# A change to a kernel

A Trainium2 kernel in Tile. Each change is traced through the code before it is run; then its result is given, and at the end why.

## The inputs

From the reference program:

~~~python
D_MODEL = 1024
BATCH = 1
SEQ = 2048
DEPTH = 1
HEAD_DIM = 64
D_MIX = D_MODEL
D_ATTN = D_MIX // 2
D_SGU = D_MIX - D_ATTN
N_ATTN_HEADS = D_ATTN // HEAD_DIM
N_SGU_GROUPS = D_SGU // HEAD_DIM
SGU_GROUP_DIM = D_SGU // N_SGU_GROUPS
D_IN_PROJ = 3 * D_ATTN + 2 * D_SGU
DILATED_BRANCHES = ((128, 1), (512, 4), (2048, 16))
SGU_CHUNK = 128
D_FF = 4 * D_MODEL
N_REL_BUCKETS = 32
REL_MAX_DISTANCE = 1024
RMS_EPS = 1e-6
LN_EPS = 1e-5
NEG_INF = -1e30
kernel_name = "hymba_dilated_attn_gmlp_sandwich"
_drawn_inputs = setup_inputs
def setup_inputs(seed: int = 0) -> dict:
    key = jax.random.key(seed)
    ks = jax.random.split(key, 16)
    f32 = jnp.float32
    def nrm(k, shape, scale):
        return jax.random.normal(k, shape, f32) * scale
    def gain(k, shape):
        return 1.0 + 0.05 * jax.random.normal(k, shape, f32)
    return {
        "x": jax.random.normal(ks[0], (BATCH, SEQ, D_MODEL), f32),
        "g_pre_mix": gain(ks[1], (DEPTH, D_MODEL)),
        "w_in": nrm(ks[2], (DEPTH, D_MODEL, D_IN_PROJ), D_MODEL ** -0.5),
        "sgu_ln_g": gain(ks[3], (DEPTH, D_SGU)),
        "sgu_ln_b": nrm(ks[4], (DEPTH, D_SGU), 0.02),
        "sgu_w": nrm(ks[5], (DEPTH, N_SGU_GROUPS, SGU_CHUNK, SGU_CHUNK), SGU_CHUNK ** -0.5),
        "sgu_b": gain(ks[6], (DEPTH, N_SGU_GROUPS, SGU_CHUNK)),
        "w_out": nrm(ks[7], (DEPTH, D_MIX, D_MODEL), D_MIX ** -0.5),
        "g_post_mix": gain(ks[8], (DEPTH, D_MODEL)),
        "g_pre_ffn": gain(ks[9], (DEPTH, D_MODEL)),
        "w_ff1": nrm(ks[10], (DEPTH, D_MODEL, D_FF), D_MODEL ** -0.5),
        "w_ff2": nrm(ks[11], (DEPTH, D_FF, D_MODEL), D_FF ** -0.5),
        "g_post_ffn": gain(ks[12], (DEPTH, D_MODEL)),
        "rel_bias": nrm(ks[13], (N_REL_BUCKETS, N_ATTN_HEADS), 0.5),
    }
def setup_inputs(seed=0):
    import zlib
    import numpy as np
    out = dict(_drawn_inputs(seed))
    spreads = {}
    factors = {'sgu_ln_b': 5.746}
    for name, (base, spread) in spreads.items():
        noise = np.random.default_rng([zlib.crc32(name.encode()), seed]).standard_normal(out[name].shape)
        drawn = base * np.exp(spread * noise) if base else spread * noise
        out[name] = __import__('jax').numpy.asarray(drawn.astype(out[name].dtype))
    for name, factor in factors.items():
        out[name] = (out[name] * factor).astype(out[name].dtype)
    return out
~~~

## The kernel

This version passes the check below. Parts that the changes do not touch are left out, as marked.

~~~python
import math
from contextlib import ExitStack
import concourse.bass as bass
import concourse.tile as tile
from concourse import mybir
from concourse.masks import make_identity
from concourse._compat import with_exitstack
F32 = mybir.dt.float32
F32R = mybir.dt.float32r
BF16 = mybir.dt.bfloat16
AF = mybir.ActivationFunctionType
ALU = mybir.AluOpType
PSUM = bass.MemoryType.PSUM
DRAM = bass.MemoryType.DRAM
P = 128
S = 2048
D = 1024
NH = 8
DH = 64
FF = 4096
# ... lines 21 to 23 left out
VPAD = 256
# ... lines 25 to 38 left out
def f32(ap):
    return ap.bitcast(F32)
def split_sbuf(nc, src, hi, lo, scale=None):
    if scale is not None:
        nc.scalar.activation(hi, src, AF.Copy, scale=scale)
        nc.vector.scalar_tensor_tensor(lo, src, scale, f32(hi), ALU.mult, ALU.subtract)
        return
    nc.scalar.copy(hi, src)
    nc.vector.tensor_tensor(lo, src, f32(hi), ALU.subtract)
def piece(nc, c, src, scale=None):
    raw = c.rp.tile([P, 512], F32, name="wraw", tag="wraw", bufs=c.nraw)
    nc.sync.dma_start(raw, src)
    wh = c.wp.tile([P, 512], F32R, name="wh", tag="wh")
    wl = c.wp.tile([P, 512], F32R, name="wl", tag="wl")
    split_sbuf(nc, raw, wh, wl, scale)
    return wh, wl
def split_psum(nc, ps, hi, lo, scale=None):
    if scale is None:
        nc.scalar.copy(hi, ps)
        nc.vector.tensor_tensor(lo, ps, f32(hi), ALU.subtract)
    else:
        nc.scalar.activation(hi, ps, AF.Copy, scale=scale)
        nc.vector.scalar_tensor_tensor(lo, ps, scale, f32(hi), ALU.mult, ALU.subtract)
# ... lines 62 to 65 left out
def rstd_pow(nc, out, ms, eps, c):
    nc.gpsimd.tensor_scalar(out, ms, eps, None, ALU.add)
# ... lines 68 to 72 left out
def bias_tables(tc, c, a, oh, pool, psum):
    nc = tc.nc
    rb = pool.tile([33, NH], F32, name="rb", tag="rb", bufs=1)
    nc.gpsimd.memset(rb, 1.0)
    nc.sync.dma_start(rb[0:32, :], a["rel_bias"])
    for br in range(3):
        sl = slice(br * 384, (br + 1) * 384)
        ohs = pool.tile([33, 384], F32, name="ohs", tag="ohs", bufs=1)
        nc.sync.dma_start(ohs, oh[:, sl])
        tabs = pool.tile([NH, 384], F32, name="tabs", tag="tabs", bufs=1)
        t = psum.tile([P, 512], F32, name="tb", tag="tp")
        nc.tensor.matmul(t[0:NH, 0:384], lhsT=rb, rhs=ohs, start=True, stop=True)
        nc.vector.tensor_copy(tabs, t[0:NH, 0:384])
        nc.sync.dma_start(c.tab[:, sl], tabs)
    for h in range(NH):
        nc.sync.dma_start(c.bt[h][:, 0:3 * 384], c.tab[h:h + 1].partition_broadcast(P))
def fload(nc, c, src):
    raw = c.fk.tile([P, 4, P], F32, name="fr", tag="fr")
    nc.sync.dma_start(raw, src)
    return raw
def fsplit(nc, c, raw):
    hi = c.fk.tile([P, 4, P], F32R, name="xh", tag="xh", bufs=2)
    lo = c.fk.tile([P, 4, P], F32R, name="xl", tag="xl", bufs=2)
# ... lines 96 to 110 stand in the diff
        hp = ctx.enter_context(tc.tile_pool(name="s1h", bufs=2))
        wk = ctx.enter_context(tc.tile_pool(name="s1k", bufs=2))
        sm = ctx.enter_context(tc.tile_pool(name="s1s", bufs=4))
        pm = ctx.enter_context(tc.tile_pool(name="s1p", bufs=6, space=PSUM))
        pt = ctx.enter_context(tc.tile_pool(name="s1t", bufs=2, space=PSUM))
        c.rp, c.nraw = wk, 6
        zctx = ExitStack()
        zp = zctx.enter_context(tc.tile_pool(name="s1z", bufs=2, side="right"))
        x2 = a["x"][0]
        def new_h():
# ... lines 121 to 123 left out
        def prep(h, blk, i):
            hh, hl = h
            r0 = blk * 512 + i * P
            xt = wk.tile([P, D], F32, name="xt", tag="xt", bufs=4)
            nc.sync.dma_start(xt, x2[r0:r0 + P, :])
            jk = wk.tile([P, D], BF16, name="jk", tag="jk", bufs=1)
            ms = sm.tile([P, 1], F32, name="ms", tag="ms")
            nc.scalar.activation(jk, xt, AF.Square, scale=1.0 / 32.0, accum_out=ms)
            rs = sm.tile([P, 1], F32, name="rs", tag="rs")
            rstd_pow(nc, rs, ms, RMS_EPS, c)
            if blk < 2:
                nc.vector.tensor_scalar(xt, xt, rs, None, ALU.mult)
            else:
                nc.scalar.activation(xt, xt, AF.Copy, scale=rs)
            ht = wk.tile([P, 8, P], F32, name="ht", tag="ht")
            ts = slice(i * P, (i + 1) * P)
            for j in range(2):
# ... lines 141 to 144 left out
                split_psum(nc, t.rearrange("p (k t) -> p k t", k=4), hh[:, 4 * j:4 * j + 4, ts], hl[:, 4 * j:4 * j + 4, ts])
            nc.gpsimd.tensor_tensor(ht, f32(hh[:, :, ts]), f32(hl[:, :, ts]), ALU.add)
            nc.scalar.dma_start(c.hd[4 * blk + i], ht)
        def prep_all(blk):
            h = new_h()
            for i in range(4):
                prep(h, blk, i)
            return h
        win = a["w_in"][0]
        def wpiece(col0, kc):
            return piece(nc, c, win[kc * P:(kc + 1) * P, col0:col0 + 512], scale=c.gmix[:, kc:kc + 1])
# ... lines 156 to 159 left out
        def chan_major(ws, h):
            hh, hl = h
            bs = banks()
            for kc in range(8):
                wh, wl = ws[kc]
                for m in range(4):
                    cs = slice(m * P, (m + 1) * P)
                    mm3(nc, bs[m], wh[:, cs], wl[:, cs], hh[:, kc, :], hl[:, kc, :], kc == 0, kc == 7)
            return bs
        def tok_major(ws, h, by_tile=False):
            hh, hl = h
            bs = banks()
            order = [(kc, m) for kc in range(8) for m in range(4)]
            if by_tile:
                order.sort(key=lambda x: x[1])
            for kc, m in order:
                ts = slice(m * P, (m + 1) * P)
                mm3(nc, bs[m], hh[:, kc, ts], hl[:, kc, ts], *ws[kc], kc == 0, kc == 7)
            return bs
        def do_v(ws, h, blk, by_tile=False):
            for m, b in enumerate(tok_major(ws, h, by_tile)):
                vt = wk.tile([P, NH, 2 * DH], F32R, name="vt", tag="vt", bufs=3)
# ... lines 182 to 196 stand in the diff
            for m, b in enumerate(tok_major(ws, h)):
                z = zp.tile([P, 512], F32, name="z", tag="z")
                nc.scalar.activation(z, b, AF.Gelu_apprx_tanh)
                st = sm.tile([P, nc.vector.BN_STATS_DIM], F32, name="st", tag="st")
                nc.vector.bn_stats(st, z)
                mv = sm.tile([P, nc.vector.BN_AGGR_DIM], F32, name="mv", tag="mv")
                nc.vector.bn_aggr(mv, st)
                rs = sm.tile([P, 1], F32, name="rs2", tag="rs2")
                rstd_pow(nc, rs, mv[:, 1:2], LN_EPS, c)
                nc.vector.tensor_scalar(z, z, mv[:, 0:1], rs, ALU.subtract, ALU.mult)
                nc.vector.tensor_tensor(z, z, lng, ALU.mult)
                nc.vector.tensor_tensor(z, z, lnb, ALU.add)
                split_sbuf(nc, z, vh[:, m, :], vl[:, m, :])
            return vh, vl
        def do_sgu(v, blk):
            vh, vl = v
            u = zp.tile([P, 4, 512], F32, name="u", tag="u", bufs=1)
            for j in range(4):
                ps = pm.tile([P, 512], F32, name="sg", tag="mm")
                for e in range(2):
                    g = 2 * j + e
                    sl = slice(g * DH, (g + 1) * DH)
                    o = ps[:, e * 256:(e + 1) * 256]
                    mm3(nc, o, wsh[:, g, :], wsl[:, g, :], vh[:, :, sl], vl[:, :, sl], True, True)
                for e in range(2):
                    g = 2 * j + e
                    sl = slice(g * DH, (g + 1) * DH)
                    o = ps[:, e * 256:(e + 1) * 256]
                    ov = o.rearrange("p (n c) -> p n c", n=4)
                    nc.scalar.activation(u[:, :, sl], ov, AF.Identity, bias=bT[:, g:g + 1])
            nc.sync.dma_start(c.sd[4 * blk:4 * blk + 4].rearrange("n p c -> p n c"), u)
# ... lines 228 to 230 left out
        def consts():
            wr = wk.tile([P, 8, P], F32, name="wr", tag="xt", bufs=4)
            nc.sync.dma_start(wr, a["sgu_w"][0].rearrange("g t s -> t g s"))
            for j in range(2):
# ... lines 235 to 237 left out
                split_psum(nc, t, wsh[:, 4 * j:4 * j + 4, :].rearrange("p a b -> p (a b)"),
                           wsl[:, 4 * j:4 * j + 4, :].rearrange("p a b -> p (a b)"))
            br = wk.tile([8, P], F32, name="br", tag="br", bufs=1)
            nc.sync.dma_start(br, a["sgu_b"][0])
            t = pt.tile([P, 512], F32, name="tpb", tag="tp")
            nc.tensor.transpose(t[:, 0:8], br, c.ident[0:8, 0:8])
            nc.vector.tensor_copy(bT, t[:, 0:8])
        def gates(ws, hs, b0, w_next, between=None):
            v = do_zv(ws, hs[0])
            if between:
                between()
# ... lines 249 to 255 stand in the diff
        w = []
        for i in range(4):
            prep(hs[0], 0, i)
            if i < 2:
                w += [wpiece(1024, kc) for kc in range(i * 4, (i + 1) * 4)]
        do_v(w, hs[0], 0, True)
        for i in range(4):
            prep(hs[1], 1, i)
        wz = wload(2048)
        do_v(w, hs[1], 1)
        lng = bcast_row(nc, zp, a["sgu_ln_g"][0:1], 512, "lng")
        lnb = bcast_row(nc, zp, a["sgu_ln_b"][0:1], 512, "lnb")
        bias_tables(tc, c, a, oh, zp, pt)
# ... lines 269 to 290 stand in the diff
        c.qk = c.fctx.enter_context(tc.tile_pool(name="s2q", bufs=2, side="right"))
        c.fk = c.fctx.enter_context(tc.tile_pool(name="s2fk", bufs=2, side="right"))
# ... lines 293 to 309 stand in the diff
        ctx.enter_context(c.fctx)
        fk = c.fk
        c.rp, c.nraw = fk, 2
        ps_s = ctx.enter_context(tc.tile_pool(name="s2ps", bufs=2, space=PSUM))
        ps_t = ctx.enter_context(tc.tile_pool(name="s2pt", bufs=3, space=PSUM))
        ps_o = ctx.enter_context(tc.tile_pool(name="s2po", bufs=1, space=PSUM))
        ps_f = ctx.enter_context(tc.tile_pool(name="s2pf", bufs=2, space=PSUM))
        dr = ctx.enter_context(tc.tile_pool(name="s2d", bufs=2, space=DRAM))
# ... lines 318 to 329 stand in the diff
            r = f(*args)
            pe = next((i for i in reversed(ins[:at]) if str(i.engine).split(".")[-1] == "PE"), None)
            if pe is not None:
                for i in ins[at:]:
                    if "DMA" in type(i).__name__:
                        tc.add_manual_dep(i, pe.name,
                                          mybir.DependencyInfo(mybir.DependencyClass.Sync, mybir.DependencyReason.DATA),
                                          reason="pace")
# ... lines 338 to 362 stand in the diff
                nc.sync.dma_start(f32(v[:, 0:17, :]), f32(vh[VPAD - 64:VPAD + S + 64].rearrange("(c p) d -> p c d", p=P)))
            elif br == 1:
                v = o.v[br] = v.rearrange("p (r c) d -> p r c d", r=4)
                v4 = vh.rearrange("(l r) d -> l r d", r=4)
                for k in range(5):
                    nc.sync.dma_start(f32(v[:, :, k, :]), f32(v4[P * k:P * k + P]))
# ... lines 369 to 380 stand in the diff
            if br == 2:
                return 0, P, 0
            nb = 16 if br == 0 else 4
            j = i % nb
            lo, hi = (64 if j == 0 else 0), (192 if j == nb - 1 else 256)
            return lo, hi, P * j - 64
        def blocks(g, w2):
            br, k = 2 - g // 4, g % 4
            if br < 2:
                return [(br, 4 * k + 2 * w2 + e, 256 * e, 256) for e in range(2)]
            return [(br, 4 * k + e, P * e, P) for e in range(4)]
        def halves(g):
            return 2 if g >= 4 else 1
        def scores(o, g, w2):
# ... lines 395 to 409 stand in the diff
            p = o.p[g, w2] = pp.tile([P, 512], F32, name="p", tag="p")
            for br, i, at, lo, hi, so in o.s.pop((g, w2)):
                cc = col(br, i)
                if lo:
# ... lines 414 to 420 stand in the diff
            st = sm.tile([16, P], F32, name="st" + tag, tag="st")
            x2 = dr.tile([S], F32, name="x2" + tag, tag="x2" + tag)
            nc.sync.dma_start(x2.rearrange("(j p r) -> p j r", j=4, r=4),
                              src[:, 1, :].rearrange("p (j r) -> p j r", r=4))
            nc.tensor.transpose(t[0:16, 0:P], src[:, 0, :], c.ident)
            nc.vector.tensor_copy(st, t[0:16, 0:P])
            x1 = dr.tile([S], F32, name="x1" + tag, tag="x1" + tag)
            q[0].dma_start(x1.rearrange("(t p) -> t p", p=P), st)
            q[1].dma_start(y[:, 1, :], x2.rearrange("(p c) -> p c", c=16))
            q[1].dma_start(y[:, 0, :], x1.rearrange("(p c) -> p c", c=16))
        def exchange(o):
            y = sm.tile([P, 2, 16], F32, name="y", tag="y")
            to_positions(o.nm, y, "a")
            yield
            o.m = sm.tile([P, 3, 16], F32, name="m", tag="m")
            mm = o.m[:, 2, :]
            nc.vector.tensor_tensor(mm, y[:, 0, :], y[:, 1, :], ALU.min)
            nc.vector.tensor_tensor(mm, mm, o.nm[:, 2, :], ALU.min)
            zt = sm.tile([16, P], F32, name="zt", tag="zt")
            z = dr.tile([S], F32, name="z", tag="z")
            nc.sync.dma_start(z.rearrange("(p c) -> p c", c=16), mm)
            nc.sync.dma_start(o.m[:, 1, :].rearrange("p (j r) -> p j r", r=4),
                              z.rearrange("(j p r) -> p j r", j=4, r=4))
            nc.sync.dma_start(zt, z.rearrange("(t p) -> t p", p=P))
            yield
            t = ps_s.tile([P, 512], F32, name="tz", tag="s")
            nc.tensor.transpose(t[:, 0:16], zt, c.ident[0:16, 0:16])
            nc.vector.tensor_copy(o.m[:, 0, :], t[:, 0:16])
        def denominators(o):
            y = sm.tile([P, 2, 16], F32, name="yd", tag="yd")
            last = o.h == NH - 1
            to_positions(o.dn, y, "b", (nc.scalar, nc.sync) if last else (nc.sync, nc.sync))
            yield
            d = sm.tile([P, 16], F32, name="d", tag="d")
            nc.vector.tensor_tensor(d, y[:, 0, :], y[:, 1, :], ALU.add)
            nc.vector.tensor_tensor(d, d, o.dn[:, 2, :], ALU.add)
            nc.vector.reciprocal(d, d)
            nc.sync.dma_start(c.rd[o.h].rearrange("(p c) -> p c", c=16), d)
        def exps(o, g, w2):
            p = o.p[g, w2]
            for br, i, at, wd in blocks(g, w2):
                lo, hi, _ = window(br, i)
                cc = col(br, i)
                nc.scalar.activation(p[:, at + lo:at + hi], p[:, at + lo:at + hi], AF.Exp, bias=o.m[:, br, cc:cc + 1],
                                     scale=-1.0, accum_out=o.dn[:, br, cc:cc + 1])
        def transposes(o, g, w2):
# ... lines 467 to 471 left out
            for w in range(4):
                sl = slice(w * P, (w + 1) * P)
                nc.tensor.transpose(ps[:, sl], p[:, sl], c.ident)
            o.s[g, w2, "t"] = ps
        def upper(o, g, w2):
# ... lines 477 to 480 left out
        def values(o, g):
            br, k = 2 - g // 4, g % 4
            if g == 0:
                o.acc = wk.tile([P, S], F32, name="acc", tag="acc", bufs=1)
            th, tl = o.t.pop(g)
            ops = o.s[g, "o"] = ps_o.tile([P, 512], F32, name="o", tag="o")
            if br < 2:
                v = o.v[br]
                todo = []
                for ch in (1, 3, 2, 0, 4):
                    vc = v[:, 4 * k + ch, :] if br == 0 else v[:, k, ch, :]
                    todo.append((vc, slice(max(0, 256 * ch - P), min(1024, 256 * ch + P)),
                                 slice(max(0, P * (ch - 1)), min(512, P * (ch + 1)))))
            else:
                todo = [(o.v[br][:, 4 * k + w, :], slice(w * P, (w + 1) * P), slice(w * P, (w + 1) * P))
                        for w in range(4)]
            for z, (vc, sl, so) in enumerate(todo):
                nc.tensor.matmul(ops[:, so], lhsT=vc, rhs=tl[:, sl], start=z == 0, stop=False)
                nc.tensor.matmul(ops[:, so], lhsT=vc, rhs=th[:, sl], start=False, stop=z == len(todo) - 1)
        def gather(o, g):
            br, k = 2 - g // 4, g % 4
            ops = o.s.pop((g, "o"))
            if br == 2:
                av = o.acc.rearrange("p (l r) -> p r l", r=16)[:, 4 * k:4 * k + 4, :]
                nc.scalar.copy(av, ops.rearrange("p (r l) -> p r l", r=4))
            elif br == 1:
                av = o.acc.rearrange("p (l r) -> p r l", r=4)[:, k, :]
# ... lines 508 to 521 stand in the diff
            return piece(nc, c, a["w_out"][0][row:row + P, n * 512:(n + 1) * 512])
        def gate():
            ws, c.wo = c.wu, []
            units, nxt, raw = c.unit + [c.sgd[0], c.sgd[1]], c.xs, c.raw
            def tail(i, u, s):
                nc.scalar.activation(u, u, AF.Tanh, scale=math.sqrt(2.0 / math.pi))
                nc.vector.scalar_tensor_tensor(u, u, 1.0, s, ALU.add, ALU.mult)
                yield 0
                t = ps_f.tile([P, 512], F32, name="ft", tag="f")
                for j in range(4):
                    nc.tensor.transpose(t[:, j * P:(j + 1) * P], u[:, j * P:(j + 1) * P], c.ident)
# ... lines 533 to 538 left out
            for i in range(16):
                ps = ps_f.tile([P, 512], F32, name="f", tag="f")
                for hf in range(2):
                    xh, xl = nxt
                    for k in range(4):
# ... lines 544 to 548 left out
                        if k == FS and raw is not None:
# ... lines 550 to 557 left out
                            s = fk.tile([P, 512], F32, name="fs", tag="fs", bufs=1)
                            nc.sync.dma_start(s, c.sd[i])
                u = fk.tile([P, 512], F32, name="fu", tag="fu", bufs=1)
                nc.scalar.activation(u, ps, AF.Square, scale=math.sqrt(0.044715))
                nc.vector.scalar_tensor_tensor(u, u, 1.0, ps, ALU.add, ALU.mult)
# ... lines 563 to 565 left out
            for i in range(16):
                xh, xl = nxt
                for n in range(2):
                    ps = ps_f.tile([P, 512], F32, name="f2", tag="f")
                    for k in range(4):
# ... lines 571 to 576 left out
                        if n == 0 and k == FS and raw is not None:
# ... lines 578 to 584 left out
                    nc.sync.dma_start(c.part[i * P:(i + 1) * P, n * 512:(n + 1) * 512], ot)
        NG = 12
        STEPS = NH * NG + NG + LEAD + 2
        heads = {}
        fill = gate()
        PRE, POST = 8 * 1000.0, 4 * 1000.0
        FT = 16 * (24 * 213 + 4 * 107) + 16 * 24 * 213
        done = [0.0]
        def filler(upto):
            while done[0] < upto * FT:
                t = next(fill, None)
                if t is None:
                    return
                done[0] += t
        jobs = {}
        def later(at, gen, gaps):
            k = 0
            parts = gen
            def run():
                nonlocal k
                if next(parts, 0) is None:
                    k += 1
# ... lines 607 to 615 stand in the diff
            cost[s_] += 860
            cost[s_ + NG + LEAD + 1] += 436 * halves(g)
            cost[s_ + NG + LEAD + 2] += 1080 if g >= 4 else 860
        lo_, hi_ = 0.0, 20000.0
        for _ in range(50):
            mid = (lo_ + hi_) / 2
            lo_, hi_ = (mid, hi_) if sum(max(0.0, mid - x) for x in cost) < FT - PRE - POST else (lo_, mid)
# ... lines 623 to 629 stand in the diff
            sa, sb, st, sv = step, step - NG - LEAD, step - NG - LEAD - 1, step - NG - LEAD - 2
# ... lines 631 to 641 stand in the diff
                    paced(loadv, heads[x // NG], br)
            if 0 <= sb < NH * NG:
                hb, gb = divmod(sb, NG)
            if 0 <= st < NH * NG:
                ht, gt = divmod(st, NG)
            if 0 <= sv < NH * NG:
                hv, gv = divmod(sv, NG)
            frac = lambda q: (plan[step] + q * (plan[step + 1] - plan[step])) / FT
            A = lambda f, w2: ga >= 0 and w2 < halves(ga) and f(heads[ha], ga, w2)
            B = lambda f, w2: gb >= 0 and w2 < halves(gb) and f(heads[hb], gb, w2)
            T = lambda f, w2: gt >= 0 and w2 < halves(gt) and f(heads[ht], gt, w2)
            B(exps, 0)
            A(scores, 0)
            A(maxima, 0)
            filler(frac(FR[0]))
            T(transposes, 0)
            T(upper, 0)
            filler(frac(FR[1]))
            B(exps, 1)
            if gv >= 0:
                values(heads[hv], gv)
                gather(heads[hv], gv)
            if gb == NG - 1:
                later(2 * step + (2 if hb == NH - 1 else 4), denominators(heads[hb]), (DG,))
            T(lower, 0)
            for run in jobs.pop(2 * step, []):
                run()
            A(scores, 1)
            A(maxima, 1)
            filler(frac(FR[2]))
            if ga == NG - 1:
                later(2 * step + 2, exchange(heads[ha]), (XG, ZG))
            T(transposes, 1)
            T(upper, 1)
            T(lower, 1)
            for run in jobs.pop(2 * step + 1, []):
                run()
            filler(frac(FR[3]))
        while jobs:
            for run in jobs.pop(min(jobs)):
                run()
        for _ in fill:
            pass
        in_order(tc, start, ("PE", "Activation"))
def stage3(tc, c, a, out):
    nc = tc.nc
    x2 = a["x"][0]
    out2 = out[0]
    w1, w2 = a["w_ff1"][0], a["w_ff2"][0]
    with ExitStack() as ctx:
        cst = ctx.enter_context(tc.tile_pool(name="s3c", bufs=1))
        hp = ctx.enter_context(tc.tile_pool(name="s3h", bufs=1))
        wk = ctx.enter_context(tc.tile_pool(name="s3k", bufs=2))
        sm = ctx.enter_context(tc.tile_pool(name="s3s", bufs=4))
        pm = ctx.enter_context(tc.tile_pool(name="s3p", bufs=6, space=PSUM))
        pt = ctx.enter_context(tc.tile_pool(name="s3t", bufs=2, space=PSUM))
        dr = ctx.enter_context(tc.tile_pool(name="s3d", bufs=1, space=DRAM))
        c.rp, c.nraw = wk, 4
        x1d = [dr.tile([1024, D], F32, name=f"x1d{e}", tag=f"x1d{e}") for e in range(2)]
        gpost = bcast_row(nc, cst, a["g_post_ffn"][0:1], D, "gpost")
        def meansq(src):
            jk = wk.tile([P, D], BF16, name="jk3", tag="jk3", bufs=1)
            ms = sm.tile([P, 1], F32, name="ms3", tag="ms3")
            nc.scalar.activation(jk, src, AF.Square, scale=1.0 / 32.0, accum_out=ms)
            rs = sm.tile([P, 1], F32, name="rs3", tag="rs3")
# ... lines 707 to 711 left out
        def normed(x1):
            rs = meansq(x1)
            nc.scalar.activation(x1, x1, AF.Copy, scale=rs)
        def turned(x1, hh, hl, i):
            for j in range(2):
# ... lines 717 to 720 left out
                split_psum(nc, t.rearrange("p (k t) -> p k t", k=4), hh[:, 4 * j:4 * j + 4, i * P:(i + 1) * P],
# ... lines 722 to 728 left out
        with ExitStack() as octx:
            op = octx.enter_context(tc.tile_pool(name="s3o", bufs=1, side="right"))
            om = octx.enter_context(tc.tile_pool(name="s3m", bufs=3, side="right"))
            orp = octx.enter_context(tc.tile_pool(name="s3r", bufs=3))
            gmix = bcast_row(nc, op, a["g_post_mix"][0:1], D, "gmix")
            def operand(i):
                sl = slice(i * P, (i + 1) * P)
                fa = om.tile([P, 4, P], F32, name="fa", tag="fa")
                fr = om.tile([P, 4, P], F32, name="fr", tag="fr")
                nc.sync.dma_start(fa, c.od[:, sl].rearrange("(k p) s -> p k s", p=P))
                rv = c.rd[:, sl].rearrange("(k e) s -> e k s", e=2)
                for e in range(2):
                    nc.sync.dma_start(fr[e * DH:(e + 1) * DH], rv[e].partition_broadcast(DH))
# ... lines 742 to 746 left out
            def rest(i):
                r = orp.tile([P, D], F32, name="r", tag="r")
                nc.sync.dma_start(r, c.part[i * P:(i + 1) * P, :])
                xt = wk.tile([P, D], F32, name="xt3", tag="xt3")
                nc.sync.dma_start(xt, x2[i * P:(i + 1) * P, :])
                return r, xt
            def post(i, r, xt):
                rs = meansq(r)
                nc.vector.scalar_tensor_tensor(r, r, rs, gmix, ALU.mult, ALU.mult)
                nc.vector.tensor_tensor(r, r, xt, ALU.add)
# ... lines 757 to 762 left out
            for i in range(16):
# ... lines 764 to 768 left out
                for n in range(2):
                    b = pm.tile([P, 512], F32, name="mo", tag="mm3")
                    ns = slice(n * 512, (n + 1) * 512)
                    for kc in range(4):
                        mm3(nc, b, mh[:, kc, :], ml[:, kc, :], *c.wo[4 * n + kc], kc == 0, kc == 3)
                        if i == 15:
                            with tc.high_priority(offset=200):
                                w1s.append(piece(nc, c, w1[(4 * n + kc) * P:(4 * n + kc + 1) * P, 0:512],
                                                 scale=c.gffn[:, 4 * n + kc:4 * n + kc + 1]))
                    nc.vector.tensor_tensor(r[:, ns], b, r[:, ns], ALU.add)
# ... lines 779 to 787 left out
        with ExitStack() as fctx:
            fp = fctx.enter_context(tc.tile_pool(name="s3f", bufs=5))
            ap_ = fctx.enter_context(tc.tile_pool(name="s3a", bufs=1))
            def load1(g):
                return [piece(nc, c, w1[kc * P:(kc + 1) * P, g * 512:(g + 1) * 512], scale=c.gffn[:, kc:kc + 1])
# ... lines 793 to 796 left out
            def ff1(h, ws):
                hh, hl = h
                fs = []
                for pr in range(2):
                    bs = [pm.tile([P, 512], F32, name=f"f{m}", tag="mm3") for m in range(4)]
                    for kc in range(8):
                        wh, wl = ws[kc]
                        for m in range(4):
                            cs = slice((2 * pr + m // 2) * P, (2 * pr + m // 2 + 1) * P)
                            ts = slice((m % 2) * 512, (m % 2 + 1) * 512)
                            mm3(nc, bs[m], wh[:, cs], wl[:, cs], hh[:, kc, ts], hl[:, kc, ts], kc == 0, kc == 7)
                    for k in range(2):
# ... lines 809 to 811 left out
                        for e in range(2):
                            b = bs[2 * k + e]
                            ts = slice(e * 512, (e + 1) * 512)
                            sq = wk.tile([P, 512], F32, name="sq", tag="sq")
# ... lines 816 to 819 left out
            def ff2(fs, ws, acc, first, last, done):
# ... lines 821 to 823 left out
                for grp in groups:
# ... lines 825 to 828 left out
                    for k, e in order:
                        n, m = grp[e]
                        fh, fl = fs[k]
                        ts = slice(m * P, (m + 1) * P)
# ... lines 833 to 837 left out
                    for b, (n, m) in zip(bs, grp):
                        av = acc[:, m, n * 512:(n + 1) * 512]
                        if first:
                            nc.scalar.copy(av, b)
                        else:
                            nc.vector.tensor_tensor(av, b, av, ALU.add)
            NG = FF // 512
            ws = w1s
            for half in range(2):
                acc = ap_.tile([P, 8, D], F32, name="acc3", tag="acc3")
                def done(i, bs):
                    x1 = wk.tile([P, D], F32, name="xf", tag="xt3")
                    rows = slice(i * P, (i + 1) * P)
                    nc.sync.dma_start(x1, x1d[half][rows, :])
                    jk = wk.tile([P, D], BF16, name="jk3", tag="jk3", bufs=1)
                    ms = sm.tile([P, 2], F32, name="ms4", tag="ms4")
                    y = wk.tile([P, D], F32, name="y", tag="y", bufs=1)
                    for n, b in enumerate(bs):
                        ns = slice(n * 512, (n + 1) * 512)
                        av = acc[:, i, ns]
                        nc.vector.tensor_tensor(av, b, av, ALU.add)
                        nc.scalar.activation(jk[:, ns], av, AF.Square, scale=1.0 / 32.0, accum_out=ms[:, n:n + 1])
                        nc.vector.tensor_tensor(y[:, ns], av, gpost[:, ns], ALU.mult)
                    rs = sm.tile([P, 1], F32, name="rs4", tag="rs4")
                    nc.gpsimd.tensor_scalar(rs, ms[:, 0:1], ms[:, 1:2], RMS_EPS, ALU.add, ALU.add)
                    nc.gpsimd.tensor_tensor(rs, rs, c.mhalf[:, 0:1], ALU.pow)
                    for n in range(2):
                        ns = slice(n * 512, (n + 1) * 512)
                        nc.vector.scalar_tensor_tensor(x1[:, ns], y[:, ns], rs, x1[:, ns], ALU.mult, ALU.add)
                        nc.sync.dma_start(out2[half * 1024 + i * P:half * 1024 + (i + 1) * P, ns], x1[:, ns])
                    if half == 0 and i < 7:
# ... lines 869 to 871 left out
                def next_in(i):
                    x1 = wk.tile([P, D], F32, name="xp", tag="xp", bufs=2)
# ... lines 874 to 877 left out
                for g in range(NG):
                    v = load2(g)
                    fs = ff1(h, ws)
                    last = g == NG - 1
                    if not last or half == 0:
                        ws = load1((g + 1) % NG)
                    if last and half == 0:
# ... lines 885 to 889 left out
def onehot():
    import numpy as np
    rel = np.arange(384) - 191
    out = np.zeros((33, 3, 384), np.float32)
    for k, dil in enumerate(DILS):
        d = rel * dil
        n = np.abs(d)
        big = 8 + (np.log(np.maximum(n, 1).astype(np.float32) / np.float32(8)) / np.float32(math.log(128.0))
                   * np.float32(8)).astype(np.int32)
        b = np.where(d > 0, 16, 0) + np.where(n < 8, n, np.minimum(big, 15))
        ok = np.abs(rel) <= 64
        out[b[ok], k, np.arange(384)[ok]] = 1.0
# ... lines 902 to 910 stand in the diff
    c.part = mk("part", [S, D], F32)
    c.tab = mk("tab", [NH, 3 * 384], F32)
    c.bt = mk("bt", [NH, P, 3 * 384 + 1], F32)
    c.od = mk("od", [512, S], F32)
    c.rd = mk("rd", [NH, S], F32)
def common(ctx, tc, c):
    nc = tc.nc
    cp = ctx.enter_context(tc.tile_pool(name="common", bufs=1))
    c.cp = cp
    c.ident = cp.tile([P, P], F32, name="ident", tag="ident")
# ... lines 921 to 929 left out
def hymba_kernel(ctx, tc, a, oh, out):
    c = Ctx()
    common(ctx, tc, c)
    dp = ctx.enter_context(tc.tile_pool(name="scratch", bufs=1, space=DRAM))
    scratch(c, lambda n, s, dt=F32R: dp.tile(s, dt, name=n, tag=n))
    c.wp = ctx.enter_context(tc.tile_pool(name="weights", bufs=8))
    c.fctx = ExitStack()
# ... lines 937 to 942 left out
_OUTS = [((1, S, D), "float32")]
def kernel(**inputs):
# ... lines 945 to 951 left out
    for name in _INS:
        arr = _np.ascontiguousarray(inputs[name])
        arrays[f"in_{name}_dram"] = arr
        args[name] = nc.dram_tensor(f"in_{name}_dram", arr.shape, _mybir.dt.from_np(arr.dtype),
                                    kind="ExternalInput").ap()
    arrays["in_onehot_dram"] = onehot()
    oh = nc.dram_tensor("in_onehot_dram", (33, 3 * 384), F32, kind="ExternalInput").ap()
    outs = []
    for i, (shape, dtype) in enumerate(_OUTS):
        dt = _mybir.dt.from_np(_np.dtype(dtype))
        outs.append(nc.dram_tensor(f"out_{i}_dram", shape, dt, kind="ExternalOutput").ap())
# ... lines 963 to 967 left out
~~~

## The check

Each version is built for the chip and then run in the instruction-level simulator with its race detector on. The run must end, and the outputs must be finite and agree with the reference within bounds. A version can fail by a data race, a semaphore race, a deadlock, NaN or inf, wrong values, a read of memory that it has not written, or a refusal by the build. The simulator fills memory that was never written with NaN and refuses most reads of bytes that still belong to an earlier tile. Tile gives a tile its slot at its first write; tiles of one tag take their slots in the order in which the code first writes them, while other ready work may be reordered; a deadlock over slots is found when the kernel is built.

## Change 1, to the kernel above

~~~diff
--- before.py
+++ after.py
@@ -96,15 +96,14 @@
     nc.gpsimd.tensor_scalar(hi, raw, 1.0, 0.0, ALU.mult, ALU.add)
     nc.gpsimd.tensor_tensor(lo, raw, f32(hi), ALU.subtract)
     return hi, lo
-def qk_tiles(c):
-    return [c.qk.tile([P, S], F32R, name=n, tag=n) for n in ("qs", "ks")]
-def qk_load(nc, c, h, qs, ks, k):
-    e, rows = k // 2, slice((k // 2) * DH, (k // 2) * DH + DH)
+def qk_load(nc, c, h, what):
+    kind, src, e = what
+    t = (c.klp if kind == "kl" else c.qk).tile([P, S], F32R, name=kind, tag=kind)
     r = slice((h % 2) * DH, (h % 2) * DH + DH)
-    if k % 2 == 0:
-        nc.sync.dma_start(f32(qs[rows]), f32(c.qd[(e + h) % 2][h // 2][r]))
-    else:
-        nc.sync.dma_start(f32(ks[rows]), f32(c.kd[0][h // 2][r]))
+    for half in range(2):
+        part = (half + h) % 2 if e is None else e
+        nc.sync.dma_start(f32(t[half * DH:half * DH + DH]), f32(src[h // 2][r, part]))
+    return t
 def stage1(tc, c, a, oh):
     nc = tc.nc
     with ExitStack() as ctx:
@@ -182,15 +181,18 @@
                 bv = b.rearrange("p (h d) -> p h d", h=NH)
                 split_psum(nc, bv, vt[:, :, 0:DH], vt[:, :, DH:])
                 r0 = blk * 512 + m * P
-                nc.sync.dma_start(f32(c.vd[VPAD + r0:VPAD + r0 + P]), f32(vt))
+                nc.sync.dma_start(f32(c.vd[:, VPAD + r0:VPAD + r0 + P].rearrange("h p d -> p h d")), f32(vt))
         def do_qk(ws, h, blk, dst, scale):
             for m, b in enumerate(chan_major(ws, h)):
                 e2 = wk.tile([P, 2, 512], F32R, name="e2", tag="vt", bufs=3)
-                eh, el = e2[:, 0, :], e2[:, 1, :]
-                split_psum(nc, b, eh, el, scale)
+                split_psum(nc, b, e2[:, 0, :], e2[:, 1, :], scale)
                 sl = slice(blk * 512, blk * 512 + 512)
-                nc.sync.dma_start(f32(dst[0][m][:, sl]), f32(eh))
-                nc.sync.dma_start(f32(dst[1][m][:, sl]), f32(el))
+                nc.sync.dma_start(f32(dst[0][m][:, :, sl]), f32(e2))
+                pq = wk.tile([P, 2, 4, P], F32, name="pq", tag="ht")
+                nc.gpsimd.tensor_copy(pq, f32(e2).rearrange("p e (l r) -> p e r l", r=4))
+                for e in range(2):
+                    nc.scalar.dma_start(f32(dst[1][m][:, e].rearrange("p (r l) -> p r l", r=4)[:, :, blk * P:blk * P + P]),
+                                        pq[:, e])
         def do_zv(ws, h):
             vh = zp.tile([P, 4, 512], F32R, name="vh", tag="vh")
             vl = zp.tile([P, 4, 512], F32R, name="vl", tag="vl")
@@ -249,7 +251,7 @@
             w = wload(w_next)
             v2 = do_zv(ws, hs[1])
             do_sgu(v, b0)
-            do_qk(w, hs[0], b0, c.qd, 0.125)
+            do_qk(w, hs[0], b0, c.q, 0.125)
             do_sgu(v2, b0 + 1)
             return w
         hs = [new_h(), new_h()]
@@ -269,22 +271,22 @@
         zeros = wk.tile([P, NH, 2 * DH], F32, name="zeros", tag="vt", bufs=3)
         nc.gpsimd.memset(zeros, 0.0)
         for r0 in (0, P, VPAD + S, VPAD + S + P):
-            nc.sync.dma_start(f32(c.vd[r0:r0 + P]), zeros)
+            nc.sync.dma_start(f32(c.vd[:, r0:r0 + P].rearrange("h p d -> p h d")), zeros)
         w = gates(wz, hs, 0, 0, consts)
-        do_qk(w, hs[1], 1, c.qd, 0.125)
+        do_qk(w, hs[1], 1, c.q, 0.125)
         w = wload(512)
-        do_qk(w, hs[0], 0, c.kd, None)
+        do_qk(w, hs[0], 0, c.k, None)
         nh = [prep_all(2)]
         wz = wload(2048)
-        do_qk(w, hs[1], 1, c.kd, None)
+        do_qk(w, hs[1], 1, c.k, None)
         nh.append(prep_all(3))
         hs = nh
         w = gates(wz, hs, 2, 0)
         zctx.close()
-        do_qk(w, hs[1], 3, c.qd, 0.125)
+        do_qk(w, hs[1], 3, c.q, 0.125)
         w = wload(512)
         for e in range(2):
-            do_qk(w, hs[e], 2 + e, c.kd, None)
+            do_qk(w, hs[e], 2 + e, c.k, None)
         w = wload(1024)
         do_v(w, hs[0], 2)
         c.wu = wload(1536)
@@ -293,17 +295,15 @@
         c.unit = [c.hd[i, :, 4 * hf:4 * hf + 4, :] for i in range(16) for hf in range(2)]
         c.xs = fsplit(nc, c, fload(nc, c, c.unit[0]))
         c.raw = fload(nc, c, c.unit[1])
-        c.qs, c.ks = qk_tiles(c)
-        for k in range(4):
-            qk_load(nc, c, 0, c.qs, c.ks, k)
+        c.first = [qk_load(nc, c, 0, w_) for w_ in (("q", c.q[1], None), ("kh", c.k[1], 0))]
         do_v(w, hs[1], 3)
 def stage2(tc, c, a):
     nc = tc.nc
     LEAD = 2
     with ExitStack() as ctx:
-        cst = ctx.enter_context(tc.tile_pool(name="s2c", bufs=1))
+        c.klp = ctx.enter_context(tc.tile_pool(name="s2c", bufs=2))
         vp = ctx.enter_context(tc.tile_pool(name="s2v", bufs=2))
-        pp = ctx.enter_context(tc.tile_pool(name="s2p", bufs=25))
+        pp = ctx.enter_context(tc.tile_pool(name="s2p", bufs=24))
         tp = ctx.enter_context(tc.tile_pool(name="s2t", bufs=2))
         wk = ctx.enter_context(tc.tile_pool(name="s2k", bufs=2))
         sm = ctx.enter_context(tc.tile_pool(name="s2s", bufs=2))
@@ -318,12 +318,11 @@
         start = len(nc.cur_bb.bb.instructions)
         class Head:
             pass
-        def bias(h):
-            t = wk.tile([P, 640], F32, name="bias", tag="bias")
-            for br, off, at, n in ((0, 127, 0, 256), (1, 127, 256, 256), (2, 191, 512, 128)):
-                ap = c.bt[h, 0:1, br * 384 + off:br * 384 + off + n]
-                nc.sync.dma_start(t[:, at:at + n], bass.AP(ap.tensor, ap.offset, [[3 * 384, P], [1, n]]))
-            return t
+        def loadb(o, br):
+            off, n = (127, 256) if br < 2 else (191, 128)
+            t = o.b[br] = wk.tile([P, n], F32, name=f"bias{br}", tag=f"bias{br}", bufs=1)
+            ap = c.bt[o.h, 0:1, br * 384 + off:br * 384 + off + n]
+            nc.sync.dma_start(t, bass.AP(ap.tensor, ap.offset, [[3 * 384, P], [1, n]]))
         def paced(f, *args):
             ins = nc.cur_bb.bb.instructions
             at = len(ins)
@@ -338,25 +337,18 @@
             return r
         def load(h):
             o = Head()
-            m, r = h // 2, slice((h % 2) * DH, (h % 2) * DH + DH)
             o.h = h
-            o.qs, o.ks = (c.qs, c.ks) if h == 0 else qk_tiles(c)
-            o.kl = cst.tile([P, S], F32R, name="kl", tag="kl", bufs=2)
+            o.q, o.k, o.qg, o.b = {}, {}, {}, {}
             o.nm = sm.tile([P, 3, 16], F32, name="nm", tag="nm")
             o.dn = sm.tile([P, 3, 16], F32, name="dn", tag="dn")
             o.p, o.s, o.t, o.v = {}, {}, {}, {}
-            def part(k):
-                if k < 4:
-                    qk_load(nc, c, h, o.qs, o.ks, k)
-                elif k == 4:
-                    for rows in (slice(0, DH), slice(DH, P)):
-                        nc.sync.dma_start(f32(o.kl[rows]), f32(c.kd[1][m][r]))
-                else:
-                    o.b = bias(h)
-            o.part = part
             return o
+        def loadq(o, br):
+            o.q[br] = qk_load(nc, c, o.h, ("q", c.q[br], None))
+        def loadk(o, lay, e):
+            o.k[lay, e] = qk_load(nc, c, o.h, (("kh", "kl")[e], c.k[lay], e))
         def loadv(o, br):
-            vh = c.vd[:, o.h, :]
+            vh = c.vd[o.h]
             v = vp.tile([P, 20, P], F32R, name="v", tag="v")
             if br == 0:
                 o.v[br] = v[:, 0:17, :]
@@ -369,12 +361,20 @@
             else:
                 o.v[br] = v[:, 0:16, :]
                 nc.sync.dma_start(f32(v[:, 0:16, :]), f32(vh[VPAD:VPAD + S].rearrange("(p r) d -> p r d", r=16)))
-        def cols(t, br, i):
+        def queries(o, br, i):
+            if br == 2:
+                return o.qg[i // 4][:, i % 4]
+            return o.q[br][:, i * P:(i + 1) * P]
+        def regroup(o, k):
+            o.qg[k] = c.klp.tile([P, 4, P], F32R, name="qg", tag="qg")
+            nc.gpsimd.tensor_copy(o.qg[k], f32(o.q[1]).rearrange("p (r l j) -> p j r l", r=4, j=4)[:, k])
+        def keys(o, br, i, e, lo, hi):
             if br == 0:
-                return t, i
+                return o.k[0, e][:, lo:hi]
+            t = o.k[1, e].rearrange("p (r l) -> p r l", r=4)
             if br == 1:
-                return t.rearrange("p (l r) -> p r l", r=4)[:, i // 4, :], i % 4
-            return t.rearrange("p (l r) -> p r l", r=16)[:, i, :], 0
+                return t[:, i // 4, lo:hi]
+            return t[:, i % 4].rearrange("p (l j) -> p j l", j=4)[:, i // 4, :]
         def col(br, i):
             return i if br != 1 else (i % 4) * 4 + i // 4
         def window(br, i):
@@ -395,15 +395,11 @@
             ps = ps_s.tile([P, 512], F32, name="s", tag="s")
             todo = []
             for br, i, at, wd in blocks(g, w2):
-                q, j = cols(o.qs, br, i)
-                kh, _ = cols(o.ks, br, i)
-                kl, _ = cols(o.kl, br, i)
                 lo, hi, base = window(br, i)
                 so = ps[:, at + lo:at + hi]
-                ql = q[:, j * P:(j + 1) * P]
-                ksl = slice(base + lo, base + hi)
-                nc.tensor.matmul(so, lhsT=ql, rhs=kl[:, ksl], start=True, stop=False)
-                nc.tensor.matmul(so, lhsT=ql, rhs=kh[:, ksl], start=False, stop=True)
+                ql = queries(o, br, i)
+                for e in (1, 0):
+                    nc.tensor.matmul(so, lhsT=ql, rhs=keys(o, br, i, e, base + lo, base + hi), start=e == 1, stop=e == 0)
                 todo.append((br, i, at, lo, hi, so))
             o.s[g, w2] = todo
         def maxima(o, g, w2):
@@ -414,7 +410,7 @@
                     nc.vector.memset(p[:, at:at + lo], 0.0)
                 if hi == 192:
                     nc.vector.memset(p[:, at + hi:at + 256], 0.0)
-                nc.vector.tensor_tensor_reduce(p[:, at + lo:at + hi], so, o.b[:, br * 256 + lo:br * 256 + hi], -1.0, 1e38,
+                nc.vector.tensor_tensor_reduce(p[:, at + lo:at + hi], so, o.b[br][:, lo:hi], -1.0, 1e38,
                                                ALU.add, ALU.min, o.nm[:, br, cc:cc + 1])
         def to_positions(src, y, tag, q=(nc.sync, nc.sync)):
             t = ps_s.tile([P, 512], F32, name="tx", tag="s")
@@ -508,14 +504,12 @@
                 nc.vector.tensor_tensor(av, ops, av, ALU.add)
             else:
                 sl = slice(512 * k, 512 * k + 512)
-                av = pp.tile([P, 512], F32, name="av", tag="p")
+                av = wk.tile([P, 512], F32, name="av", tag="av", bufs=1)
                 nc.vector.tensor_tensor(av, ops, o.acc[:, sl], ALU.add)
-                lo = wk.tile([DH, 512], F32, name="lo", tag="lo", bufs=1)
-                nc.sync.dma_start(lo, av[DH:P])
-                later(2 * step + 1 + 1, combine(o, av, lo, sl), ())
-        def combine(o, av, lo, sl):
-            nc.gpsimd.tensor_tensor(lo, lo, av[0:DH], ALU.add)
-            nc.gpsimd.dma_start(c.od[o.h * DH:(o.h + 1) * DH, sl], lo)
+                nc.sync.dma_start(c.od[o.h * DH:(o.h + 1) * DH, sl], av[0:DH])
+                later(2 * step + 1 + 1, combine(o, av, sl), ())
+        def combine(o, av, sl):
+            nc.gpsimd.dma_start(c.od[o.h * DH:(o.h + 1) * DH, sl], av[DH:P], accum_op=ALU.add)
             return
             yield
         def out_piece(row, n):
@@ -607,9 +601,11 @@
                     jobs.setdefault(at + sum(gaps[:k]), []).append(run)
             jobs.setdefault(at, []).append(run)
         FR = (0.35, 0.6, 0.85, 1.0)
-        heads[0] = load(0)
-        for k in range(4, 6):
-            heads[0].part(k)
+        heads[0] = o = load(0)
+        o.q[1], o.k[1, 0] = c.first
+        loadk(o, 1, 1)
+        regroup(o, 0)
+        loadb(o, 2)
         cost = [0.0] * STEPS
         for s_ in range(NH * NG):
             g = s_ % NG
@@ -623,7 +619,10 @@
         plan = [PRE]
         for x in cost:
             plan.append(plan[-1] + max(0.0, lo_ - x))
-        XG, ZG, DG, LQ = 3, 6, 5, 3
+        XG, ZG, DG = 3, 6, 5
+        LOADS = {0: [(loadb, 0, 1), (loadk, 0, 0, 0), (regroup, 0, 1)], 1: [(loadk, 0, 0, 1), (regroup, 0, 2)],
+                 2: [(loadq, 0, 0), (regroup, 0, 3)], 8: [(loadq, 1, 1), (loadk, 1, 1, 0)], 9: [(loadk, 1, 1, 1)],
+                 3: [(loadb, 0, 0)], 10: [(loadb, 1, 2)], 11: [(regroup, 1, 0)]}
         VL = 0
         filler(PRE / FT)
         for step in range(STEPS):
@@ -631,11 +630,11 @@
             ga = gb = gt = gv = -1
             if sa < NH * NG:
                 ha, ga = divmod(sa, NG)
-                if ha + 1 < NH:
-                    if ga == LQ:
-                        heads[ha + 1] = load(ha + 1)
-                    if LQ <= ga < LQ + 6:
-                        paced(heads[ha + 1].part, ga - LQ)
+                if ga == 8 and ha + 1 < NH:
+                    heads[ha + 1] = load(ha + 1)
+                for f, d, *rest_ in LOADS.get(ga, []):
+                    if ha + d < NH:
+                        paced(f, heads[ha + d], *rest_)
             for br in range(3):
                 x = sb - 4 * (2 - br) + VL
                 if x >= 0 and x % NG == 0 and x // NG < NH:
@@ -902,9 +901,9 @@
         out[32, k, ~ok] = NEG
     return out.reshape(33, 3 * 384)
 def scratch(c, mk):
-    c.vd = mk("vd", [S + 2 * VPAD, NH, 2 * DH])
-    c.qd = [[mk(f"qd{e}{m}", [P, S]) for m in range(4)] for e in range(2)]
-    c.kd = [[mk(f"kd{e}{m}", [P, S]) for m in range(4)] for e in range(2)]
+    c.vd = mk("vd", [NH, S + 2 * VPAD, 2 * DH])
+    c.q = [[mk(f"q{n}{m}", [P, 2, S]) for m in range(4)] for n in range(2)]
+    c.k = [[mk(f"k{n}{m}", [P, 2, S]) for m in range(4)] for n in range(2)]
     c.hd = mk("hd", [16, P, 8, P], F32)
     c.sd = mk("sd", [16, P, 512], F32)
     c.sgd = mk("sgd", [16, P, 4, P], F32)
~~~

### Trace

1. Hunks in order.
- `qk_load` makes one [128, 2048] F32R tile (tag `q`, `kh` in `c.qk`; `kl` in `c.klp`) and fills it with two DMAs from `src[h // 2][r, part]`.
- `do_v` and the zero padding write `c.vd` in head-major form.
- `do_qk` writes `dst[0][m]` from `e2`, makes a permuted copy `pq` on GpSimd (tag `ht`), and writes it to `dst[1][m]`.
- Call sites use `c.q`, `c.k`; `c.first` loads `q` and `kh` of layout 1 for head 0.
- Pools: `s2c` becomes `c.klp` with bufs 2; `s2p` goes from 25 to 24.
- `loadb`: tags `bias0..2`, bufs 1. `load`, `loadq`, `loadk`, `loadv` follow.
- `queries`, `regroup` (tag `qg`, bufs 2), `keys`; `scores` uses them, and `maxima` reads `o.b[br]`.
- `gather`: `av` gets its own tag, bufs 1; `combine` becomes an accumulating DMA into `c.od`.
- Prologue, `LOADS` table, and DRAM shapes.

2. Layouts. For block `blk`, `pq[p,e,r,l] = e2[p,e,4l+r]`, stored at column r·512 + blk·128 + l. Token s = 4L + r sits at column r·512 + L. All four blocks are written for q (0 and 2 in `gates`, 1 and 3 outside) and for k, before `c.first`. `pq` is 2·4·128·4 = 4096 bytes, the same as `ht` [8,128] F32, so the tag does not grow. Both GpSimd operands are in SBUF and dim 0 stays the partition.

3. Does each branch pick the old tokens?
- br 0: `o.q[0][:, i*P:(i+1)*P]` and `o.k[0,e][:, lo:hi]` in natural order, as before.
- br 1, i = 6: query columns 768..895 = r 1, L 256..383; the old form was r = 6//4 = 1, block 6%4 = 2. Keys `t[:, i//4, lo:hi]` match.
- br 2: residue i = 4j + r, token 16l + 4j + r, L = 4l + j, column r·512 + 4l + j. `regroup` uses "(r l j)" with l = 128, `qg[k][:, r]` gives i = 4k + r; `queries` reads `qg[i//4][:, i%4]`. Keys `t[:, i%4]` split "(l j)" at j = i//4. For i = 13: r 1, j 3, tokens 16l + 13 on both sides.
- q tile: halves hold parts (h%2, (h+1)%2), hi and lo stacked; `kh` and `kl` repeat one part in both halves. The 128-row contraction gives (qh+ql)·k, as before. Indices agree.

4. Names before first read. Groups 0..3 are br 2, 4..7 br 1, 8..11 br 0. br 2 needs `qg`, `k[1,*]`, `b[2]`; br 1 needs `q[1]`, `k[1,*]`, `b[1]` (ga 0); br 0 needs `q[0]` (ga 2), `k[0,0]` (ga 0), `k[0,1]` (ga 1), `b[0]` (ga 3). For head h+1: `load` at ga 8 precedes the table; `q[1]`, `k[1,0]` at 8, `k[1,1]` at 9, `b[2]` at 10, `qg[0]` at 11. `qg[1..3]` come at ga 0..2, each one step before group 1..3. Every dictionary entry exists in time. For h = 7 the `ha + d < NH` test drops the d = 1 entries.

5. Slot rings with two slots.
- `q`: q1(0), q0(0), q1(1), q0(1). q1(h+1) at ga 8 waits for q1(h), last read by scores of group 7 and `regroup` at ga 2, both earlier. q0(h+1) at ga 2 waits for q0(h), last read at ga 11 of h.
- `kh`: k10(h+1) at ga 8 waits for k10(h), last read at group 7. k00(h+1) at ga 0 waits for k00(h), last read at group 11 of the step before. `kl` follows the same pattern one step later.
- `qg`: qg[2] at ga 1 waits for qg[0], read in step 0; qg[3] at ga 2 waits for qg[1]; qg[0] of h+1 waits for qg[2].
- `bias1` at ga 0 follows group 7, `bias0` at ga 3 follows group 11, `bias2` at ga 10 follows group 3.
Each wait points backwards in program order, so these rings hold no cycle.

6. The `p` ring at 24. Allocation per head: 4·1 + 8·2 = 20 tiles. A `p` made at step s is read by `exps` at s+14 and by `transposes` at s+15. Within a step, A0 precedes T0 and A1 precedes T1. At A0 of step s, groups s−15..s−1 are live plus the new one; at A1, the first half of s−15 has gone. Sixteen consecutive groups are 12 (20 tiles) plus four more. With s−15..s−12 all in 4..11, for example s ≡ 7: groups s−15..s−1 hold 20 + 6 = 26 before A0, which exceeds even the old 25. That disagrees with the passing code, so the release point is reread: `sb = step − 14`, `st = step − 15`. Groups allocated at steps s−15..s−1 are fifteen groups: s−12..s−1 give 20, s−15..s−13 are congruent to s−3..s−1.

7. Resolution. For s ≡ 7 those are groups 4, 5, 6: 26 tiles only if all are live. The value `LEAD = 2` is printed, and `o.p[g, w2]` is created at the line in `maxima`. The first lines of `transposes` (467 to 471) and the order forced by `in_order` are left out. `in_order(tc, start, ("PE", "Activation"))` names PE and Activation, not the vector engine, and the first write of `p` is a vector instruction. A `p` allocation can therefore slide later until the slot frees: `maxima` at step s waits for `transposes` of an older group on PE. PE order is the constraint: scores(s, 0), T0(s), scores(s, 1), T1(s), with `ps_s` holding two banks. scores can run two tiles ahead of `maxima`. So the old 25 worked with a lag absorbed by the score banks, while `av` also took `p` slots.

8. How much lag is available? Take step s with groups s−15..s all two-halved at the ends (s ≡ 7..11). Number the tiles. The score tile for A1(s) needs the bank of the tile two back, A1(s−1), so `maxima` A1(s−1) must be done. Live then: groups s−15 second half through s−1, since T0(s) precedes scores A1(s) on PE: 26 − 1 = 25. For scores A0(s): `maxima` A0(s−1) done, with T up to T1(s−1) done, live groups s−15..s−2 plus one: 24 + 1 = 25. Both need 25 slots, which equals the old constant exactly. With 24: scores A0(s) waits for the bank, the bank waits for `maxima` A0(s−1), that waits for a `p` slot, and the slot frees only at T0(s), which stands behind scores A0(s) on PE. First reached at s = 19: groups 4..17 hold 16 + 4 + 4 = 24, plus A0(18) = 25. The old `av` tiles in tag `p` would have needed a 26th slot at such steps, but gather of groups 8..11 falls at s ≡ 0..3: at s ≡ 1, groups 10, 11, 0 give 20 + 5 − 1 = 24. The peak at s ≡ 7..11 never contained `av`, so moving `av` out frees nothing there. A cycle follows, provided `in_order` fixes PE order as its name and arguments indicate; its body is left out.

9. Accumulating DMA. The sync DMA writes `c.od` rows from `av[0:DH]`; `combine` adds `av[DH:P]` to the same bytes from GpSimd. The Trainium skill, "DMA: Bandwidth & Descriptors", allows accumulation only from the GpSimd queue and requires waiting for the earlier DMA's completion. `c.od` is a pool tile, so the write-then-accumulate is a tracked dependency. `av` with bufs 1 is rewritten at step+1 in `gather`, before `jobs.pop(2*step)` runs `combine` for job 2·step+2; the new `av` waits for a reader traced later on another queue, which is resolvable.

10. Space. Added: `qg` 4 KiB, `av` 2 KiB. Removed: one `p` 2 KiB, `lo` 2 KiB, bias 5 KiB down to 2.5 KiB. Net is small; the total cannot be formed.

11. Weighing. Layouts, names and the new rings close. The `p` ring needs 25 slots from step 19 and has 24, with PE held in order; the forecast is a slot deadlock found at build.

Verdict before the run: it deadlocks (chance of passing: 22 in 100).

### Result

The version deadlocked.

~~~text
DeadlockException: Deadlock detected!
Tile wraw_6119 (needed by I-6120, InstDMACopy from kernel.py::50) is waiting for a slot of tag 'wraw' (without tag= or offset=, a tile's tag is its name) of pool 's2fk' (bufs=2); all of that tag's slots are held by wraw_6013, wraw_6060.
Tile fs_4614 (needed by I-4615, InstDMACopy from kernel.py::553) is waiting for a slot of tag 'fs' (without tag= or offset=, a tile's tag is its name) of pool 's2fk' (bufs=1); all of that tag's slots are held by fs_4316.
Tile xh_4556 (needed by I-4558, InstTensorScalarPtr from kernel.py::96) is waiting for a slot of tag 'xh' (without tag= or offset=, a tile's tag is its name) of pool 's2fk' (bufs=2); all of that tag's slots are held by xh_4289, xh_4410.
Tile fr_4813 (needed by I-4814, InstDMACopy from kernel.py::91) is waiting for a slot of tag 'fr' (without tag= or offset=, a tile's tag is its name) of pool 's2fk' (bufs=2); all of that tag's slots are held by fr_4414, fr_4560.
Tile p_4365 (needed by I-4366, InstMemset from kernel.py::410) is waiting for a slot of tag 'p' (without tag= or offset=, a tile's tag is its name) of pool 's2p' (bufs=24); all of that tag's slots are held by p_3662, p_3693, p_3713, p_3734, p_3751, p_3782, p_3802, p_3823, p_3848, p_3879, p_3901, p_3921, p_3939, p_3969, p_3990, p_4010, p_4038, p_4101, p_4154, p_4207, p_4250, p_4282, p_4309, p_4348.
Tile s_4421 (needed by I-4422, InstMatmult from kernel.py::402) is waiting for a slot of tag 's' (without tag= or offset=, a tile's tag is its name) of pool 's2ps' (bufs=2); all of that tag's slots are held by s_4360, s_4401.
If the tiles on a line above must be live at the same time, raise bufs= for their tag or give some of them another tag.
  line 962, in kernel: with _tile.TileContext(nc) as tc:
~~~

## Trying a fix

Step 8 found it: line 410's memset fits `p_4365` as the first half of step 18; the 24 holders fit groups 4 to 17. `s_4360` and `s_4401` leave `s_4421`, scores of step 19, no bank. A 25th slot is needed; returning `av` to `p` pays for it.

~~~diff
--- before.py
+++ after.py
@@ -304,5 +304,5 @@
         c.klp = ctx.enter_context(tc.tile_pool(name="s2c", bufs=2))
         vp = ctx.enter_context(tc.tile_pool(name="s2v", bufs=2))
-        pp = ctx.enter_context(tc.tile_pool(name="s2p", bufs=24))
+        pp = ctx.enter_context(tc.tile_pool(name="s2p", bufs=25))
         tp = ctx.enter_context(tc.tile_pool(name="s2t", bufs=2))
         wk = ctx.enter_context(tc.tile_pool(name="s2k", bufs=2))
@@ -505,5 +505,5 @@
             else:
                 sl = slice(512 * k, 512 * k + 512)
-                av = wk.tile([P, 512], F32, name="av", tag="av", bufs=1)
+                av = pp.tile([P, 512], F32, name="av", tag="p")
                 nc.vector.tensor_tensor(av, ops, o.acc[:, sl], ALU.add)
                 nc.sync.dma_start(c.od[o.h * DH:(o.h + 1) * DH, sl], av[0:DH])
~~~

The `p` ring again has the slots, tile order and `av` position of the passing kernel, so transposes can free group 4 in time. Space for `p`, `qg` and the biases is 56.5 KiB, against 57 before the change with `lo` counted. The accumulating DMA may hold `av` a little longer than the old add, but no printed PE work precedes it in a cycle. Hidden races or value faults in the new loads remain possible. Chance of passing: 85 in 100.

The patched version passed the check.

The run confirms that with 25 slots and `av` back in tag `p` the build finds an order and the check passes; the patched version was not run on a chip. This cures the fault for the check. It gives up the smaller `p` ring and the separate tag of `av`. Neither edit was run alone. Placing `T(transposes, 0)` before `A(scores, 0)` would not be enough with 24 slots: by the count in step 8, the second half of the scores needs 25 slots as well, with only the first half of the old group freed. That `transposes` frees the slot rests on left-out lines.

## Why change 1 failed

The rule comes from the message: `bufs=` of a tag has to cover all of its tiles that are live at the same time. Before the change the 25th slot alone protected this order of scores and transposes. Moving `av` out of `p` frees nothing at the step that stalls, since the first `av` is written at step 24.

On a chip. The build stops while the instructions are being ordered, so no program exists and nothing reaches a chip.

The trace in hindsight. Step 8 decided it: its count of 24 live tiles with one more wanted agrees with the message, and the patched version passed with 25 slots. Step 7 rested on the left-out lines of `transposes` for the release of `p`, and step 8 on the left-out body of `in_order`; the message and the pass fit both readings. Step 9 took the write and the accumulate into `c.od` as a tracked dependency, and the pass agrees: the patched version keeps that DMA. With `av` in tag `p`, the pass says nothing of `av` with `bufs=1`. For step 10, the pass shows that the patched pools fit; whether 25 slots and a separate `av` fit together was not run.

To carry over. When `bufs` of a ring shrinks because one user left the tag, count the live tiles at the worst step of the software pipeline and check whether the removed user was live at that step. Where an engine's order is forced, check that the instruction freeing the slot does not stand behind one that waits for it.
